# Two-layer adaLN network: gated mixing, causal attention, and 64-expert mixture layers

A Trainium2 kernel in Tile, and a series of changes to it. Each change is traced through the code, then its result is given.

The kernel takes 256 token rows through a gated mixing layer, a causal attention layer and, after each, a mixture of 64 experts plus a shared expert, with modulation vectors produced by `ada` and `kvada` blocks. Weights stream from HBM on the sync queue into tiles tagged `wa` and `wb`, held in three slots each in `wp` and two and one in the phase pool `own`, and `after()` keeps the loads in code order. `_plan` packs the experts of a layer into 58 blocks of 64 slots. Step `b` of `run` does `gate_up`, `act`, `flip` and `place` for block `b`, `down` for block `b - 1` and `scatter` for block `b - 2`, which adds into four PSUM banks `acc`. Data dependencies between tiles and the slot counts of each tag order the engines, and a runtime loop takes experts whose tokens exceed their capacity.

## The inputs

The reference program's inputs, by name, type and shape:

~~~text
x: float32 [1, 256, 1024]
c: float32 [1, 1024]
ada_w: float32 [2, 1024, 6144]
ada_b: float32 [2, 6144]
norm_mix: float32 [2, 1024]
norm_ffn: float32 [2, 1024]
a_w_in: float32 [1, 1024, 4096]
a_b_in: float32 [1, 4096]
a_ln_g: float32 [1, 2048]
a_ln_b: float32 [1, 2048]
a_w_s: float32 [1, 8, 128, 128]
a_b_s: float32 [1, 8, 128]
a_w_out: float32 [1, 2048, 1024]
kv_norm: float32 [1024]
kv_ada_w: float32 [1024, 2048]
kv_ada_b: float32 [2048]
kv_w_k: float32 [1024, 1024]
kv_w_v: float32 [1024, 1024]
b_w_q: float32 [1, 1024, 1024]
b_w_o: float32 [1, 1024, 1024]
moe_router: float32 [2, 1024, 64]
moe_bias: float32 [2, 64]
moe_w_gate: float32 [2, 64, 1024, 256]
moe_w_up: float32 [2, 64, 1024, 256]
moe_w_down: float32 [2, 64, 256, 1024]
sh_w_gate: float32 [2, 1024, 256]
sh_w_up: float32 [2, 1024, 256]
sh_w_down: float32 [2, 256, 1024]
final_norm: float32 [1024]
~~~

## The kernel

This version passes the check below. Parts that the changes do not touch are left out, as marked.

~~~python
from contextlib import ExitStack, nullcontext
import concourse.bass as bass
import concourse.tile as tile
from concourse import mybir
from concourse.bass import ds
from concourse._compat import with_exitstack
F32 = mybir.dt.float32
F32R = mybir.dt.float32r
BF16 = mybir.dt.bfloat16
I32 = mybir.dt.int32
AF = mybir.ActivationFunctionType
ALU = mybir.AluOpType
AX = mybir.AxisListType
P = 128
D = 1024
KT = 8
NE = 64
NJ = 96
RMS_EPS = 1e-6
LN_EPS = 1e-5
STATIC = (3, 3)
NPRE = 3
SDOWN = 2
LAG = 3.0
def _plan(s0):
    caps = [96] * s0
    n = NE - s0
    dyn = [160, 128, 128, 128] + [96] * 7 + [64] * 18
    dyn += [32] * (n - len(dyn))
    caps += dyn[:n]
    odd = [k for k in range(s0, NE) if caps[k] % 64]
    items = [[k] for k in range(s0, NE) if caps[k] % 64 == 0]
    first = [list(range(a, min(a + 2, s0))) for a in range(0, s0, 2)]
    for p in first:
        if len(p) == 1 and caps[p[0]] % 64:
            p.append(odd.pop())
    while odd:
        items.append([odd.pop(0)] + ([odd.pop()] if odd else []))
    cost = lambda p: sum(caps[k] for k in p) / 64 * 0.9 - len(p)
    items.sort(key=cost)
    last, items = items[:1], items[1:]
    seq = [k for p in first for k in p]
    lag = LAG + sum(cost(p) for p in first)
    while items:
        p = items.pop(-1 if lag <= 1.0 else 0)
        lag = max(0.0, lag + cost(p))
        seq += p
    seq += last[0]
    units = []
    blocks = []
    pend = None
    for k in seq:
        c = caps[k]
        base = 0
        while c - base >= 64:
            blocks.append([(k, base, 64)])
            base += 64
        if c - base:
            if pend is None:
                pend = (k, base, 32)
            else:
                blocks.append([pend, (k, base, 32)])
                pend = None
    if pend is not None:
        blocks.append([pend, None])
    for blk in blocks:
        if len(blk) == 1:
            k, base, _ = blk[0]
            units += [(k, base), (k, base + 32)]
        else:
            for s in blk:
                units.append((s[0], s[1]) if s else (NE + 1, 0))
    while len(units) % 8:
        units.append((NE + 1, 0))
    return caps, seq, blocks, units
PLANS = [_plan(s) for s in STATIC]
SAME = [STATIC.index(s) for s in STATIC]
NUS = [len(p[3]) for p in PLANS]
_TAB = {}
# ... lines 80 to 83 left out
    def add(name, a):
        nonlocal at
        a = np.broadcast_to(np.asarray(a, np.float32), (P, np.shape(a)[-1]))
        _TAB[name] = (at, a.shape[1])
        at += a.shape[1]
        cols.append(a)
# ... lines 90 to 109 left out
_TABV = _tab()
NTAB = _TABV.shape[1]
PK = {"c": (0, 8), "bu": (8, 16), "lng": (24, 16), "nmix0": (40, 8), "nffn0": (48, 8),
      "nmix1": (56, 8), "nffn1": (64, 8), "kvn": (72, 8),
      "adab0": (80, 32), "adab1": (112, 32), "kvab": (144, 16)}
NPK = 160
@with_exitstack
def tile_model(ctx: ExitStack, tc: tile.TileContext, A: dict, out: bass.AP):
    nc = tc.nc
    V, S, G, T = nc.vector, nc.scalar, nc.gpsimd, nc.tensor
    cst = ctx.enter_context(tc.tile_pool(name="cst", bufs=1))
    wp = ctx.enter_context(tc.tile_pool(name="wp", bufs=1))
    big = ctx.enter_context(tc.tile_pool(name="big", bufs=5))
    sb = ctx.enter_context(tc.tile_pool(name="sb", bufs=1))
    ps = ctx.enter_context(tc.tile_pool(name="ps", bufs=4, space=bass.MemoryType.PSUM))
    uid = [0]
    def nm(s):
        uid[0] += 1
        return f"{s}_{uid[0]}"
    def b8(shape=(P, KT, 256), dt=F32):
        return big.tile(list(shape), dt, tag="b8", name=nm("b8"))
    def s2(shape, dt=F32):
        return sb.tile(list(shape), dt, tag="s2", name=nm("s2"), bufs=6)
    def h1(shape, dt=F32):
        return sb.tile(list(shape), dt, tag="h1", name=nm("h1"), bufs=5)
    def sm(shape, dt=F32, tag="sm", bufs=5):
        return sb.tile(list(shape), dt, tag=tag, name=nm(tag), bufs=bufs)
    def g4(shape, dt=F32):
        return sb.tile(list(shape), dt, tag="g4", name=nm("g4"), bufs=2)
    def wk(shape=(P, 512), dt=F32):
        return ps.tile(list(shape), dt, tag="wk", name=nm("wk"), bufs=4)
    def accs():
        return [ps.tile([P, 512], F32, tag="acc", name=nm("acc"), bufs=4) for _ in range(4)]
    issued = []
    def after(back=1):
        return tc.issue_after(issued[-back]) if len(issued) >= back else nullcontext()
    def load_w(src, n=6144, xa=None, xb=None):
        wa = wb = None
        with after():
            if n >= 4096:
                wa = (xa or wp).tile([P, 4096], F32, tag="wa", name=nm("wa"), bufs=2 if xa else 3)
                ins = nc.sync.dma_start(wa, src[:, 0:4096])
            if n % 4096:
                wb = (xb or wp).tile([P, 2048], F32, tag="wb", name=nm("wb"), bufs=1 if xb else 3)
                ins = nc.sync.dma_start(wb, src[:, n - 2048:n])
        issued.append(ins.ins)
        return wa, wb
    def load_cols(src, i, n, k=KT):
        wa, wb = load_w(src[:, i * 6144:i * 6144 + n], n)
        if wa is not None:
            wa = wa.rearrange("p (k n) -> p k n", k=k)
        if wb is not None:
            wb = wb.rearrange("p (k n) -> p k n", k=k if k == KT else 2)
        return wa, wb
    nsplit = [0]
    def halves(src, pool, eng=None):
        a, b = src.shape[1], src.shape[2]
        t = pool.tile([P, 2, a, b], F32R, tag="scr", name=nm("scr"), bufs=4)
        S.copy(t[:, 0], src)
        nsplit[0] += 1
        (eng or (G if nsplit[0] % 4 == 0 else V)).tensor_tensor(t[:, 1], src, t[:, 0], ALU.subtract)
        return t
    def mm3(out, lhs, rhs, start, stop):
        T.matmul(out, lhs[0], rhs[0], start=start, stop=False, skip_group_check=True)
        T.matmul(out, lhs[0], rhs[1], start=False, stop=False, skip_group_check=True)
        T.matmul(out, lhs[1], rhs[0], start=False, stop=stop, skip_group_check=True)
    pk = cst.tile([P, NPK], F32, name="pk")
    nc.sync.dma_start(pk, A["pk"])
    xt = cst.tile([P, 2, D], F32, name="xt")
    tab = cst.tile([P, NTAB], F32, name="tab")
    def tb(name, rows=P):
        a, n = _TAB[name]
        return tab[0:rows, a:a + n]
    def pkc(name):
        a, n = PK[name]
        return pk[:, a:a + n]
    onesf = cst.tile([P, P], F32, name="onesf")
    G.memset(onesf, 1.0)
    ident = cst.tile([P, P], F32, name="ident")
    G.affine_select(ident, onesf, [[-1, P]], ALU.is_equal, 0.0, base=0, channel_multiplier=1)
    identb = cst.tile([P, P], BF16, name="identb")
    V.tensor_copy(identb, ident)
    onesb = cst.tile([P, P], BF16, name="onesb")
    G.memset(onesb, 1.0)
    c64b = cst.tile([P, NE], BF16, name="c64b")
    G.memset(c64b, 64.0)
    tri = cst.tile([P, P], BF16, name="tri")
    G.affine_select(tri, onesb, [[1, P]], ALU.is_ge, 0.0, base=0, channel_multiplier=-1)
    tris = cst.tile([NE, NE], BF16, name="tris")
    G.affine_select(tris, onesb[0:NE, 0:NE], [[1, NE]], ALU.is_gt, 0.0, base=0, channel_multiplier=-1)
    mhalf = cst.tile([P, 2], F32, name="mhalf")
    G.memset(mhalf, -0.5)
    pidxb = cst.tile([NE, 1], BF16, name="pidxb")
    G.iota(pidxb, [[0, 1]], base=0, channel_multiplier=1, allow_small_or_imprecise_dtypes=True)
    cs = cst.tile([P, KT], F32, name="cs")
    S.activation(cs, pkc("c"), AF.Silu)
    def ada_block(wsrc, biasT, i, dstT, nt=3, gate=None, quiet=False):
        wa, wb = load_w(wsrc, 6144 if nt == 3 else 4096)
        wav = wa.rearrange("p (k n) -> p k n", k=KT)
# ... lines 209 to 225 left out
        def part(c, n):
            return sa[:, c:c + n] if c < 512 else sb_[:, c - 512:c - 512 + n]
# ... lines 228 to 242 left out
    gb = cst.tile([16, 256], F32, name="gb")
    adaT = [cst.tile([P, 32], F32, name=f"adaT{l}") for l in range(2)]
    kvT = cst.tile([P, 16], F32, name="kvT")
    g1 = [None, None]
    g2 = [None, None]
    def ada(l, i, quiet=False):
        gate = {}
        for j in range(3):
            n = 3 * i + j - 16
            if n == 0:
                g1[l] = g4((P, D))
            if n == 4:
                g2[l] = g4((P, D))
            if n >= 0:
                gate[j] = (8 * l + n, (g1 if n < 4 else g2)[l][:, 256 * (n % 4):256 * (n % 4) + 256])
        return ada_block(A["wada"][l, i], pkc(f"adab{l}"), i, adaT[l], 3, gate, quiet)
    def kvada(i, quiet=False):
        n = 768 if i < 2 else 512
        return ada_block(A["wkva"][:, i * 6144:i * 6144 + n * 8], pkc("kvab"), i, kvT, n // 256, None, quiet)
    def scale_of(sc, norm, name):
        a = cst.tile([P, KT], F32, name=name)
        V.scalar_tensor_tensor(a, sc, 1.0, norm, ALU.add, ALU.mult)
        return a
    def pieces(x):
        return [x[:, q // 2, 512 * (q % 2):512 * (q % 2) + 512] for q in range(4)]
# ... lines 268 to 283 left out
    def normed(xs):
        rt = b8((P, 2, D))
        r = rstd_of(xs, rt)
        ro = pieces(rt)
        for q in (0, 2, 1, 3):
            if q < 2:
                V.tensor_scalar(ro[q], xs[q], r[:, 0:1], None, ALU.mult)
            else:
                S.activation(ro[q], xs[q], AF.Copy, scale=r[:, 1:2])
        return rt, r
    def keep(xs):
        for q, o in enumerate(pieces(xt)):
            (V.tensor_copy if q % 2 else S.copy)(o, xs[q])
    def transposed(rt, tags=("wk",) * 4):
        o = []
        for c2 in range(KT // 2):
            pt = ps.tile([P, 2, 256], F32, tag=tags[c2], name=nm(tags[c2]), bufs=4)
            for cc in range(2):
                for tt in range(2):
                    c = 2 * c2 + cc
                    T.transpose(pt[:, cc, tt * P:(tt + 1) * P], rt[:, tt, c * P:(c + 1) * P], ident)
                o.append(pt[:, cc, :])
        return o
    def feature_major(rt, a, b):
        o = b8()
        for c, pt in enumerate(transposed(rt)):
            if c % 2 == 0:
                V.tensor_scalar(o[:, c, :], pt, a[:, c:c + 1], b[:, c:c + 1], ALU.mult, ALU.add)
            else:
                S.activation(o[:, c, :], pt, AF.Identity, bias=b[:, c:c + 1], scale=a[:, c:c + 1])
        return o
    def feature_major_halves(rt, mods, outs, tags=("wk",) * 4):
        pts = transposed(rt, tags)
        for (hi, lo), (a, b) in zip(outs, mods):
            for c, pt in enumerate(pts):
                S.activation(hi[:, c, :], pt, AF.Identity, bias=b[:, c:c + 1], scale=a[:, c:c + 1])
                t = h1((P, 256))
                V.scalar_tensor_tensor(t, pt, a[:, c:c + 1], hi[:, c, :], ALU.mult, ALU.subtract)
                V.tensor_scalar(lo[:, c, :], t, b[:, c:c + 1], None, ALU.add)
    def project_T(w, src, ep, pool):
        for q in range(w.shape[2] // P):
            h = halves(w[:, :, q * P:(q + 1) * P], pool)
            pu = wk((P, 256))
            for k in range(KT):
                mm3(pu, [h[:, 0, k, :], h[:, 1, k, :]], [src[0][:, k, :], src[1][:, k, :]], k == 0, k == KT - 1)
            ep(q, pu)
    def project(w, src, ep, pool, banks=None):
        for q in range(w.shape[2] // 256):
            pv = [wk((P, 256)) for _ in range(2)]
            for kh in range(2):
                h = halves(w[:, 4 * kh:4 * kh + 4, q * 256:(q + 1) * 256], pool)
                for tt in range(2):
                    for k in range(4):
                        kk = 4 * kh + k
                        c = slice(tt * P, (tt + 1) * P)
                        mm3(pv[tt], [src[0][:, kk, c], src[1][:, kk, c]], [h[:, 0, k, :], h[:, 1, k, :]], kk == 0, kk == KT - 1)
            for tt in range(2):
                ep(q, tt, pv[tt])
    def residual(x, acc, g):
        tmp = []
        for q in range(4):
            tmp.append(s2((P, 512)))
            hs = slice(512 * (q % 2), 512 * (q % 2) + 512)
            V.tensor_tensor(tmp[q], acc[q], g[:, hs], ALU.mult)
        for q, eng in enumerate((V, V, V, V)):
            xs = x[:, q // 2, 512 * (q % 2):512 * (q % 2) + 512]
            eng.tensor_tensor(xs, xs, tmp[q], ALU.add)
    def moe(l, own, xs, inps, quiet):
        def om(shape, dt=F32, tag="sm", bufs=5):
            return own.tile(list(shape), dt, tag=tag, name=nm(tag), bufs=bufs)
        caps, seq, blocks, units = PLANS[l]
        NU = len(units)
# ... lines 356 to 445 left out
        slotU = om([P, 2, NU], tag="slotU", bufs=1)
        V.tensor_tensor(slotU, psu, tb(f"base{SAME[l]}").unsqueeze(1).to_broadcast([P, 2, NU]), ALU.subtract)
        wsel = om([P, 2, NE])
        wsum = om([P, 2], tag="t1", bufs=8)
        for tt in range(2):
            V.scalar_tensor_tensor(wsel[:, tt, :], cr[:, tt, :], -2.5e38, sc[:, tt, :], ALU.is_lt, ALU.mult,
                                   accum_out=wsum[:, tt:tt + 1])
        wrec = om([P, 2], tag="t1", bufs=8)
        V.reciprocal(wrec, wsum)
        for tt in range(2):
            V.tensor_scalar(wsel[:, tt, :], wsel[:, tt, :], wrec[:, tt:tt + 1], 2.5, ALU.mult, ALU.mult)
        pgt = wk((NE, 256))
        for tt in range(2):
            T.transpose(pgt[:, tt * P:(tt + 1) * P], wsel[:, tt, :], ident)
        GT = om([NE, 256], tag="GT", bufs=1)
        S.copy(GT, pgt)
        pgu = wk((P, 2, NU))
        for tt in range(2):
            T.matmul(pgu[:, tt, :], GT[:, tt * P:(tt + 1) * P], puf, start=True, stop=True)
        gu = om([P, 2, NU, 2], F32R, tag="gu", bufs=1)
        V.tensor_copy(gu[:, :, :, 0], pgu)
        V.tensor_tensor(gu[:, :, :, 1], pgu, gu[:, :, :, 0], ALU.subtract)
        capc = om([NE, 1], tag="t1", bufs=8)
        jk2 = om([NE, NE])
        V.scalar_tensor_tensor(jk2, pr, 1.0, tb(f"caps{SAME[l]}", NE), ALU.mult, ALU.mult, accum_out=capc)
        exc = om([NE, 1], tag="t1", bufs=8)
        V.tensor_tensor(exc, cnt, capc, ALU.subtract)
        ovf = om([NE, 1], tag="t1", bufs=8)
        jk3 = om([NE, 4], tag="t2", bufs=6)
        V.tensor_scalar(jk3, tb("m64", NE), exc, 0.0, ALU.is_lt, ALU.add, accum_out=ovf)
# ... lines 476 to 479 left out
        T.matmul(pv[:, 1:2], onesb[0:NE, 0:NE], ovb, start=True, stop=True)
        ost = om([NE, 2], tag="t1", bufs=8)
        V.tensor_copy(ost, pv)
        ints = om([1, NJ + 1], I32, tag="ints", bufs=1)
        V.tensor_copy(ints[:, NJ:NJ + 1], ost[0:1, 1:2])
        tj = om([NE, NJ])
        V.tensor_scalar(tj, tb("iota", NE)[:, 0:NJ], ost[:, 0:1], None, ALU.subtract)
        inb = om([NE, NJ])
        V.tensor_scalar(inb, tj, 0.0, None, ALU.is_ge)
        ohj = om([NE, NJ], tag="ohj", bufs=1)
        V.scalar_tensor_tensor(ohj, tj, ovf, inb, ALU.is_lt, ALU.mult)
        bmj = om([NE, NJ], tag="bmj", bufs=1)
        V.tensor_scalar(tj, tj, 64.0, capc, ALU.mult, ALU.add)
        V.tensor_tensor(bmj, tj, ohj, ALU.mult)
        pe = wk((1, NJ))
        ohjb = om([NE, NJ], BF16, tag="ohjb", bufs=1)
        V.tensor_copy(ohjb, ohj)
        T.matmul(pe, pidxb, ohjb, start=True, stop=True)
        V.tensor_copy(ints[:, 0:NJ], pe)
        ends = [f() for f in quiet[:NPRE]]
        swa, swb = load_w(A["wsh"][l], 6144, None if l else own, None if l else own)
        swa = swa.rearrange("p (k n) -> p k n", k=KT)
        ends += [f() for f in quiet[NPRE:]]
        weights = {}
        gate = g2[l]
        def gated(wb):
            w = wb.rearrange("p (k n) -> p k n", k=2)
            G.tensor_tensor(w, w, gate.unsqueeze(1).to_broadcast([P, 2, D]), ALU.mult)
            return w
        def get_w(k):
            while k not in weights:
                kk = seq[len(weights)]
                if kk < STATIC[l]:
                    src = A["wexp"][l * NE + kk]
                else:
                    with after(3):
                        e = nc.sync.value_load(order[0:1, kk:kk + 1], min_val=0, max_val=NE - 1)
                    src = A["wexp"][ds(e + l * NE, 1)].rearrange("o p n -> p (o n)")
                n = len(weights)
                wa, wb = load_w(src, 6144, own if n % 5 in (2, 4) else None, own if n % 4 == 3 else None)
                weights[kk] = (wa.rearrange("p (k n) -> p k n", k=KT), gated(wb))
            return weights[k]
        acc = []
        def begin():
            acc.extend(accs())
            for q, x in enumerate(pieces(xt)):
                T.matmul(acc[q], ident, x, start=True, stop=True, skip_group_check=True)
        def shared_down():
            for k in range(2):
                for tt in range(2):
                    for hf in range(2):
                        T.matmul(acc[2 * tt + hf], hid[:, k, tt * P:(tt + 1) * P], swb[:, k, hf * 512:(hf + 1) * 512],
                                 start=False, stop=True, skip_group_check=True)
        groups = {}
        def prep(g):
            u0 = 8 * g
            oh = om([P, 2, 256], F32R, tag="oh", bufs=1)
            V.tensor_tensor(oh.rearrange("p t (u i) -> p t u i", i=32),
                            slotU[:, :, u0:u0 + 8].unsqueeze(3).to_broadcast([P, 2, 8, 32]),
                            tb("iota")[:, 1:33].unsqueeze(1).unsqueeze(1).to_broadcast([P, 2, 8, 32]), ALU.is_equal)
            pu = om([NE, 8, 32], BF16, tag="pu", bufs=2)
            V.tensor_scalar(pu, tb(f"rk{SAME[l]}", NE)[:, u0:u0 + 8].unsqueeze(2).to_broadcast([NE, 8, 32]),
                            rank, None, ALU.is_equal)
            pw = wk((P, 2, 8))
# ... lines 544 to 548 left out
            wm = om([P, 2, 8], tag="t2", bufs=6)
            V.tensor_tensor(wm, pw, tb("wmask").unsqueeze(1).to_broadcast([P, 2, 8]), ALU.mult)
            wr = om([P, 2], tag="t1", bufs=8)
            V.tensor_reduce(wr, wm, AX.X, ALU.add)
            ws = om([P, 2, 2], tag="ws", bufs=3)
# ... lines 554 to 556 left out
        def gather(g, c):
            oh, pu, ws, hg = groups[g]
            pg = wk((P, 2, 256))
            for cc in range(2):
                d = 2 * c + cc
                n = 0
                for tt in range(2):
                    for half in (rh, rl):
                        T.matmul(pg[:, cc, :], half[:, tt, d * P:(d + 1) * P], oh[:, tt, :], start=(n == 0), stop=(n == 3))
                        n += 1
            V.tensor_scalar(hg[:, 2 * c, :], pg[:, 0, :], sc2[:, 2 * c:2 * c + 1], sh2[:, 2 * c:2 * c + 1], ALU.mult, ALU.add)
            S.activation(hg[:, 2 * c + 1, :], pg[:, 1, :], AF.Identity, bias=sh2[:, 2 * c + 1:2 * c + 2],
                         scale=sc2[:, 2 * c + 1:2 * c + 2])
        def gate_up(hsrc, segs):
            pg = wk((P, 256))
            for k in range(KT):
                for q in range(2):
                    for a, n, w in segs:
                        T.matmul(pg[64 * q + a:64 * q + a + n, :], hsrc(k, a, a + n), w[0][:, k, q * 256:(q + 1) * 256],
                                 start=(k == 0), stop=(k == KT - 1))
            return pg
        def act(pg, wcol):
            hd = h1((P, 256))
            S.activation(hd[64:128, :], pg[0:64, :], AF.Silu)
            V.scalar_tensor_tensor(hd[64:128, :], pg[64:128, :], wcol, hd[64:128, :], ALU.mult, ALU.mult)
            return hd
        def flip(hd):
            pt = wk((P, 2, 64))
            for k in range(2):
                T.transpose(pt[:, k, :], hd[64:128, k * P:(k + 1) * P], ident[64:128, 64:128])
            ht = om([P, 2, 64], tag="ht", bufs=2)
            S.copy(ht, pt)
            return ht
        def down(ht, segs):
            py = wk()
            for k in range(2):
                for q in range(2):
                    for a, n, w in segs:
                        T.matmul(py[64 * q + a:64 * q + a + n, :], ht[:, k, a:a + n], w[1][:, k, q * 512:(q + 1) * 512],
                                 start=(k == 0), stop=(k == 1))
            t0 = s2((P, 512), F32R)
            S.copy(t0[0:64, :], py[0:64, :])
            V.tensor_tensor(t0[64:128, :], py[0:64, :], t0[0:64, :], ALU.subtract)
            t1 = s2((P, 512), F32R)
            S.copy(t1[64:128, :], py[64:128, :])
            V.tensor_tensor(t1[0:64, :], py[64:128, :], t1[64:128, :], ALU.subtract)
            return t0, t1
        def place(pu, idx):
            pp = wk((P, 256))
            for q in range(2):
                T.matmul(pp[64 * q:64 * q + 64, :], pu, slotT, start=True, stop=True)
            st = h1((P, 256), F32R)
            V.tensor_scalar(st, pp, idx, None, ALU.is_equal)
            return st
        def scatter(st, t01):
            for tt in range(2):
                for hf in range(2):
                    T.matmul(acc[2 * tt + hf], st[:, tt * P:(tt + 1) * P], t01[hf], start=False, stop=True,
                             skip_group_check=True)
        def segs_of(b):
            blk = blocks[b]
            if len(blk) == 1:
                return [(0, 64, get_w(blk[0][0]))]
            if blk[1] is None:
                return [(0, 64, get_w(blk[0][0]))]
            return [(0, 32, get_w(blk[0][0])), (32, 32, get_w(blk[1][0]))]
        ng = NU // 8
        prep(0)
        for c in range(4):
            gather(0, c)
        hid = g4((P, 2, 256))
        for f in range(2):
            pg = ps.tile([P, 2, 256], F32, tag="acc", name=nm("acc"), bufs=4)
            for q in range(2):
                for k in range(KT):
                    T.matmul(pg[:, q, :], swa[:, k, q * 256 + f * P:q * 256 + (f + 1) * P], hT[:, k, :],
                             start=(k == 0), stop=(k == KT - 1))
            sg = h1((P, 256))
            S.activation(sg, pg[:, 0, :], AF.Silu)
            V.tensor_tensor(hid[:, f, :], pg[:, 1, :], sg, ALU.mult)
        for f in ends:
            f()
        swb = gated(swb)
        def run(b0, b1):
            st_ht, st_y, st_s = {}, {}, {}
            segs = {}
            for b in range(b0, b1 + 2):
                if b < b1:
                    g, j = divmod(b, 4)
                    if j == 0 and g + 1 < ng:
                        prep(g + 1)
                    segs[b] = segs_of(b)
                    hg = groups[g][3]
                    pg = gate_up(lambda k, a0, a1: hg[:, k, j * 64 + a0:j * 64 + a1], segs[b])
                    hd = act(pg, groups[g][2][64:128, j // 2, j % 2:j % 2 + 1])
                if b0 <= b - 1 < b1:
                    st_y[b - 1] = down(st_ht.pop(b - 1), segs[b - 1])
                if b < b1:
                    st_ht[b] = flip(hd)
                    i0, _ = _TAB[f"idx{SAME[l]}"]
                    st_s[b] = place(groups[g][1][:, 2 * j:2 * j + 2, :].rearrange("e u i -> e (u i)"),
                                    tab[:, i0 + b:i0 + b + 1])
                if b0 <= b - 2 < b1:
                    scatter(st_s.pop(b - 2), st_y.pop(b - 2))
                if b < b1 and g + 1 < ng:
                    gather(g + 1, j)
                if b == 1:
                    begin()
                if b == SDOWN:
                    shared_down()
        nov = nc.values_load(ints[0:1, NJ:NJ + 1], min_val=0, max_val=NJ)
        run(0, nblk)
        issued.clear()
        with tc.If(nov > 0):
            with tc.For_i(0, nov, 1) as iv:
                e = nc.sync.value_load(ints[0:1, ds(iv, 1)], min_val=0, max_val=NE - 1)
                wa, wb = load_w(A["wexp"][ds(e + l * NE, 1)].rearrange("o p n -> p (o n)"), 6144, own, own)
                w = (wa.rearrange("p (k n) -> p k n", k=KT), gated(wb))
                oc = om([NE, 2], tag="t1", bufs=8)
                V.tensor_copy(oc[:, 0:1], ohj[:, ds(iv, 1)])
                V.tensor_copy(oc[:, 1:2], bmj[:, ds(iv, 1)])
                ob = om([NE, NE], BF16, tag="ob", bufs=1)
                V.tensor_copy(ob, oc[:, 0:1].to_broadcast([NE, NE]))
                bb = om([NE, P], BF16, tag="bb", bufs=1)
                V.tensor_copy(bb, oc[:, 1:2].to_broadcast([NE, P]))
                pq = wk((P, 8))
                for tt in range(2):
                    T.matmul(pq[:, tt:tt + 1], slotT[:, tt * P:(tt + 1) * P], ob[:, 0:1], start=True, stop=True)
                    T.matmul(pq[:, 2 + tt:3 + tt], GT[:, tt * P:(tt + 1) * P], oc[:, 0:1], start=True, stop=True)
                T.matmul(pq[:, 4:5], bb, onesb[0:NE, 0:1], start=True, stop=True)
                q5 = om([P, 8], tag="q5", bufs=1)
                V.tensor_copy(q5[:, 0:5], pq[:, 0:5])
                V.tensor_scalar(q5[:, 0:2], q5[:, 0:2], q5[:, 4:5], None, ALU.subtract)
                gr2 = om([P, 2, 2], F32R, tag="gr2", bufs=1)
                V.tensor_copy(gr2[:, :, 0], q5[:, 2:4])
                V.tensor_tensor(gr2[:, :, 1], q5[:, 2:4], gr2[:, :, 0], ALU.subtract)
                oh = s2((P, 2, 2, 64), F32R)
                for tt in range(2):
                    V.tensor_scalar(oh[:, tt], tb("iota")[:, 1:65].unsqueeze(1).to_broadcast([P, 2, 64]), q5[:, tt:tt + 1],
                                    None, ALU.is_equal)
                pw = wk((P, 2))
                for tt in range(2):
                    T.matmul(pw, oh[:, tt].rearrange("p r i -> p (r i)"), gr2[:, tt, :], start=(tt == 0), stop=(tt == 1))
                wc = om([P, 1], tag="t1", bufs=8)
                V.tensor_reduce(wc, pw, AX.X, ALU.add)
                hg = s2((P, KT, 64))
                for d in range(KT):
                    pg = wk((P, 64))
                    n = 0
# ... lines 706 to 710 left out
                sg = [(0, 64, w)]
                pg = gate_up(lambda k, a0, a1: hg[:, k, a0:a1], sg)
                y = down(flip(act(pg, wc[64:128, :])), sg)
                ic = om([P, 1], tag="t1", bufs=8)
                V.tensor_tensor(ic, tb("half"), q5[:, 4:5], ALU.add)
                scatter(place(ob, ic), y)
        issued.clear()
        return acc
    def phase(name):
        return tc.tile_pool(name=name, bufs=1, reuse_waits="tile")
    later = [lambda i=i: ada(0, i) for i in range(3, 8)]
    later += [lambda: kvada(0)]
    begun = []
    def fill(n=1):
        for f in begun:
            f()
        begun[:] = [f() for f in later[:n]]
        del later[:n]
    with phase("pb") as pool:
        ends = [ada(0, 0)]
# ... lines 731 to 735 left out
        wT = pool.tile([P, 8, P], F32, tag="wT", name="wT")
# ... lines 737 to 740 left out
        hT = [pool.tile([P, KT, 256], F32R, tag="hh", name=nm("hh"), bufs=2) for _ in range(2)]
# ... lines 742 to 758 left out
        def u_out(c, pu):
            S.activation(uT[c // 8][:, c % 8, :], pu, AF.Gelu_apprx_tanh, bias=pkc("bu")[:, c:c + 1])
# ... lines 761 to 770 left out
        for i in range(3):
            for w in load_cols(A["win"][:, 16384:], i, 6144 if i < 2 else 4096):
                if w is None:
                    continue
                n = w.shape[2]
                bv = s2((P, n))
                nc.sync.dma_start(bv, A["bv"][:, c:c + n].to_broadcast([P, n]))
                def v_out(q, tt, pv):
                    dst = v[tt][:, c + q * 256:c + q * 256 + 256]
                    V.tensor_tensor(dst, pv, bv[:, q * 256:q * 256 + 256], ALU.add)
                    S.activation(dst, dst, AF.Gelu_apprx_tanh)
                project(w, hT, v_out, pool)
                c += n
            fill()
        for tt in range(2):
            st = pool.tile([P, 4, 6], F32, tag="bn", name=nm("bn"), bufs=2)
            for q in range(4):
                V.bn_stats(st[:, q, :], v[tt][:, q * 512:(q + 1) * 512])
            mv = sm([P, 2], tag="t1", bufs=8)
            V.bn_aggr(mv, st)
            rs = sm([P, 1], tag="t1", bufs=8)
            V.tensor_scalar(rs, mv[:, 1:2], LN_EPS, None, ALU.add)
            rs2 = sm([P, 1], tag="t1", bufs=8)
            G.tensor_tensor(rs2, rs, mhalf[:, 0:1], ALU.pow)
            V.tensor_scalar(v[tt], v[tt], mv[:, 0:1], rs2, ALU.subtract, ALU.mult)
        acc = accs()
        dc = 0
        for i in range(3):
            wa, wb = load_cols(A["wout"], i, 6144 if i < 2 else 4096, 4)
            for q in range(6 if wb is not None else 4):
                w = wa[:, q:q + 1, :] if q < 4 else wb[:, q - 4:q - 3, :]
                pp = wk((P, 2, P))
                for tt in range(2):
                    T.matmul(pp[:, tt, :], v[tt][:, dc * P:(dc + 1) * P], wT[:, dc // 2, :], start=True, stop=True)
                u = uT[dc // 8][:, dc % 8, :]
                sv = h1((P, 2, P))
                V.scalar_tensor_tensor(sv, pp, pkc("lng")[:, dc:dc + 1], t2[:, dc:dc + 1, :].to_broadcast([P, 2, P]),
                                       ALU.mult, ALU.add)
                V.tensor_tensor(u, u, sv.rearrange("p a b -> p (a b)"), ALU.mult)
                y = s2((P, 2, 256), F32R)
                S.copy(y[:, 0, :], u)
                V.tensor_tensor(y[:, 1, :], u, y[:, 0, :], ALU.subtract)
                h = halves(w, pool)
                for tt in range(2):
                    for hf in range(2):
                        cs_ = slice(tt * P, (tt + 1) * P)
                        ns_ = slice(hf * 512, (hf + 1) * 512)
                        mm3(acc[2 * tt + hf], [y[:, 0, cs_], y[:, 1, cs_]], [h[:, 0, 0, ns_], h[:, 1, 0, ns_]],
                            dc == 0, dc == 15)
                dc += 1
            fill()
        fill(0)
        residual(xt, acc, g1[0])
    def qkvo(i):
        return load_cols(A["wqkvo"], i, 6144 if i < 5 else 2048)
    with phase("pm0") as own:
        acc = moe(0, own, pieces(xt), False, [lambda i=i: kvada(i, True) for i in (1, 2)] + [lambda i=i: ada(1, i, True) for i in range(3)])
    got = [qkvo(i) for i in range(3)]
    with phase("pe") as pool:
        later += [lambda i=i: ada(1, i) for i in range(3, 7)]
        scm = scale_of(adaT[1][:, 8:16], pkc("nmix1"), "scm1")
        sck = scale_of(kvT[:, 8:16], pkc("kvn"), "sck")
        rt, _ = normed(acc)
        hk = [b8(dt=F32R) for _ in range(2)]
        hq = [pool.tile([P, KT, 256], F32R, tag="hh", name=nm("hh"), bufs=2) for _ in range(2)]
        keep(acc)
        feature_major_halves(rt, [(sck, kvT[:, 0:8]), (scm, adaT[1][:, 0:8])], [hk, hq], ("wk", "wk", "acc", "acc"))
        msk = sm([P, P], tag="msk", bufs=1)
        G.memset(msk, 0.0)
        G.affine_select(msk, msk, [[-1, P]], ALU.is_ge, -1.0e30, base=0, channel_multiplier=1)
        kT = b8()
        vt = b8((P, 2, D))
        def k_out(c, pu):
            S.copy(kT[:, c, :], pu)
        def v_out(c, tt, pv):
            (V.tensor_copy if tt else S.copy)(vt[:, tt, c:c + 256], pv)
        project_T(got[0][0], hk, k_out, pool)
        project_T(got[0][1], hk, lambda q, pu: k_out(4 + q, pu), pool)
        fill()
        project_T(got[1][0][:, :, 0:256], hk, lambda q, pu: k_out(6 + q, pu), pool)
        project(got[1][0][:, :, 256:512], hk, lambda q, tt, pv: v_out(0, tt, pv), pool)
        project(got[1][1], hk, lambda q, tt, pv: v_out(256, tt, pv), pool)
        fill()
        project(got[2][0], hk, lambda q, tt, pv: v_out(512 + 256 * q, tt, pv), pool)
        oT = (b8(dt=F32R), b8(dt=F32R))
        def ac(shape):
            return ps.tile(list(shape), F32, tag="acc", name=nm("acc"), bufs=4)
        def queries(pu):
            qT = s2((P, 2, 256))
            G.memset(qT[64:128, 0, :], 0.0)
            G.memset(qT[0:64, 1, :], 0.0)
            V.tensor_scalar(qT[0:64, 0, :], pu[0:64, :], 0.125, None, ALU.mult)
            S.activation(qT[64:128, 1, :], pu[64:128, :], AF.Copy, scale=0.125)
            return qT
        def soft(hp, qT):
            pms = []
            for par in range(2):
                sx = ac((P, 384))
                T.matmul(sx[:, 0:128], qT[:, par, 0:128], kT[:, hp, 0:128], start=True, stop=True)
                T.matmul(sx[:, 128:384], qT[:, par, 128:256], kT[:, hp, :], start=True, stop=True)
                pm = pool.tile([P, 384], F32, tag="pm", name=nm("pm"), bufs=4)
                sv = sx.rearrange("p (a b) -> p a b", b=P)
                V.tensor_tensor(sv[:, 0:3:2, :], sv[:, 0:3:2, :], msk.unsqueeze(1).to_broadcast([P, 2, P]), ALU.add)
                mx = sm([P, 2], tag="t1", bufs=8)
                V.tensor_reduce(mx[:, 0:1], sx[:, 0:128], AX.X, ALU.max, negate=True)
                V.tensor_reduce(mx[:, 1:2], sx[:, 128:384], AX.X, ALU.max, negate=True)
                sums = sm([P, 2], tag="t1", bufs=8)
                S.activation(pm[:, 0:128], sx[:, 0:128], AF.Exp, bias=mx[:, 0:1], accum_out=sums[:, 0:1])
                S.activation(pm[:, 128:384], sx[:, 128:384], AF.Exp, bias=mx[:, 1:2], accum_out=sums[:, 1:2])
                rc = sm([P, 2], tag="t1", bufs=8)
                V.reciprocal(rc, sums)
                V.tensor_scalar(pm[:, 0:128], pm[:, 0:128], rc[:, 0:1], None, ALU.mult)
                V.tensor_scalar(pm[:, 128:384], pm[:, 128:384], rc[:, 1:2], None, ALU.mult)
                pms.append(pm)
            return pms
        def mix(hp, pms):
            pts = []
            for pm in pms:
                tp = wk((P, 384))
                for q in range(3):
                    T.transpose(tp[:, q * P:(q + 1) * P], pm[:, q * P:(q + 1) * P], ident)
                pT = s2((P, 384))
                S.copy(pT, tp)
                pts.append(pT)
            po = wk((P, 256))
            for par in range(2):
                h = 2 * hp + par
                o = po[64 * par:64 * par + 64, :]
                T.matmul(o, vt[:, 0, h * 64:h * 64 + 64], pts[par][:, 0:256], start=True, stop=False)
                T.matmul(o[:, 128:256], vt[:, 1, h * 64:h * 64 + 64], pts[par][:, 256:384], start=False, stop=True)
            S.copy(oT[0][:, hp, :], po)
            V.tensor_tensor(oT[1][:, hp, :], po, oT[0][:, hp, :], ALU.subtract)
        asked, ready = [], []
        def attend(hp, pu):
            if pu is not None:
                asked.append((hp, queries(pu)))
            if len(ready) and hp > 1:
                mix(*ready.pop(0))
            if asked and asked[0][0] < hp:
                ready.append((asked[0][0], soft(*asked[0])))
                del asked[0]
        project_T(got[2][1], hq, attend, pool)
        fill()
        wa, wb = qkvo(3)
        project_T(wa, hq, lambda q, pu: attend(2 + q, pu), pool)
        fill()
        project_T(wb, hq, lambda q, pu: attend(6 + q, pu), pool)
        wa, wb = qkvo(4)
        fill(0)
        _, wc = qkvo(5)
        attend(8, None)
        attend(9, None)
        acc = accs()
        for q, x in enumerate(pieces(xt)):
            T.matmul(acc[q], ident, x, start=True, stop=True, skip_group_check=True)
        c = 0
        for w in (wa, wb, wc):
            for q in range(w.shape[2] // 256):
                hf, off = divmod(c, 512)
                for kh in range(2):
                    wq = w[:, 4 * kh:4 * kh + 4, q * 256:(q + 1) * 256]
                    G.tensor_tensor(wq, wq, g1[1][:, c:c + 256].unsqueeze(1).to_broadcast([P, 4, 256]), ALU.mult)
                    h = halves(wq, pool, V)
                    for tt in range(2):
                        for k in range(4):
                            cs_ = slice(tt * P, (tt + 1) * P)
                            mm3(acc[2 * tt + hf][:, off:off + 256], [oT[0][:, 4 * kh + k, cs_], oT[1][:, 4 * kh + k, cs_]],
                                [h[:, 0, k, :], h[:, 1, k, :]], False, True)
                c += 256
    with phase("pm1") as own:
        acc = moe(1, own, acc, True, [lambda: ada(1, 7, True)])
    fn = b8((P, D))
    nc.sync.dma_start(fn, A["fnorm"].to_broadcast([P, D]))
    yt = b8((P, 2, D))
    r = rstd_of(acc, yt)
    yo = pieces(yt)
    for q in range(4):
        c = slice(512 * (q % 2), 512 * (q % 2) + 512)
        V.scalar_tensor_tensor(yo[q], acc[q], r[:, q // 2:q // 2 + 1], fn[:, c], ALU.mult, ALU.mult)
        nc.sync.dma_start(out[q // 2 * P:(q // 2 + 1) * P, c], yo[q])
def _layout(inputs):
    import numpy as np
    f = {k: np.asarray(v) for k, v in inputs.items()}
    def cols(v):
        return np.ascontiguousarray(v.reshape(-1, P).T)
    def kmajor(w):
        return w.reshape(-1, P, w.shape[1]).transpose(1, 0, 2)
    def split(w, parts):
        t = kmajor(w)
        o, a = [], 0
        for n in parts:
            o.append(t[:, :, a:a + n].reshape(P, -1))
            a += n
        return np.ascontiguousarray(np.concatenate(o, axis=1))
# ... lines 965 to 988 left out
    def expert(g, u, d):
        gu = np.concatenate([kmajor(g), kmajor(u)], axis=2).reshape(P, -1)
        return np.concatenate([gu, kmajor(d).reshape(P, -1)], axis=1)
# ... lines 992 to 999 left out
def kernel(**inputs):
# ... lines 1001 to 1005 left out
    A = {k: nc.dram_tensor(f"in_{k}_dram", v.shape, mybir.dt.from_np(v.dtype), kind="ExternalInput").ap()
         for k, v in lay.items()}
    o = nc.dram_tensor("out_0_dram", (256, D), F32, kind="ExternalOutput").ap()
# ... lines 1009 to 1013 left out
~~~

## The check

Each version is built for the chip and then run in the instruction-level simulator with its race detector on. The run must end, and the outputs must be finite and agree with the reference within bounds. A version can fail by a data race (a PSUM bank conflict among them), a semaphore race, a deadlock, NaN or inf, wrong values, a read of memory that it has not written, or a refusal by the build. The simulator fills memory that was never written with NaN and refuses most reads of bytes that still belong to an earlier tile. Tile gives a tile its slot at its first write; tiles of one tag take their slots in the order in which the code first writes them, while other ready work may be reordered; a deadlock over slots is found when the kernel is built.

## Change 1, to the kernel above

This one passes the check and is taken as given; a later change starts from it.

~~~diff
--- before.py
+++ after.py
@@ -516,7 +516,7 @@
                         e = nc.sync.value_load(order[0:1, kk:kk + 1], min_val=0, max_val=NE - 1)
                     src = A["wexp"][ds(e + l * NE, 1)].rearrange("o p n -> p (o n)")
                 n = len(weights)
-                wa, wb = load_w(src, 6144, own if n % 5 in (2, 4) else None, own if n % 4 == 3 else None)
+                wa, wb = load_w(src, 6144, own if n % 5 in (2, 4 - l) else None, own if n % 4 == 3 - l else None)
                 weights[kk] = (wa.rearrange("p (k n) -> p k n", k=KT), gated(wb))
             return weights[k]
         acc = []
@@ -608,10 +608,10 @@
             st = h1((P, 256), F32R)
             V.tensor_scalar(st, pp, idx, None, ALU.is_equal)
             return st
-        def scatter(st, t01):
+        def scatter(st, t01, start=False):
             for tt in range(2):
                 for hf in range(2):
-                    T.matmul(acc[2 * tt + hf], st[:, tt * P:(tt + 1) * P], t01[hf], start=False, stop=True,
+                    T.matmul(acc[2 * tt + hf], st[:, tt * P:(tt + 1) * P], t01[hf], start=start, stop=True,
                              skip_group_check=True)
         def segs_of(b):
             blk = blocks[b]
@@ -910,7 +910,7 @@
                 ready.append((asked[0][0], soft(*asked[0])))
                 del asked[0]
         project_T(got[2][1], hq, attend, pool)
-        fill()
+        fill(2)
         wa, wb = qkvo(3)
         project_T(wa, hq, lambda q, pu: attend(2 + q, pu), pool)
         fill()
~~~

## Change 2, to the kernel above

~~~diff
--- before.py
+++ after.py
@@ -20,7 +20,8 @@
 LN_EPS = 1e-5
 STATIC = (3, 3)
 NPRE = 3
-SDOWN = 2
+SDOWN = 6
+SRES = 24
 LAG = 3.0
 def _plan(s0):
     caps = [96] * s0
~~~

The change moves `shared_down` from step 2 of the block loop to step 6 and adds a constant `SRES` that nothing printed reads. Two things are to be checked: whether layer 0's `swb` gives up the single `wb` slot of `own` without waiting for work that needs the next tile there, and whether the `acc` matmuls of `shared_down` still follow `begin` and precede every reader of `acc`.

In layer 0 `swb` is loaded with `own`, whose `wb` tag has `bufs=1`. `_plan` starts `seq` with 0, 1, 2, 63, so expert 63 is `n` = 3 and `n % 4 == 3` sends its `wb` to that same slot. Block 4 is experts 2 and 63; its `down` runs at step 5 and its `scatter` at step 6, in a line that stands before `if b == SDOWN:`.

The circle closes over that one slot. Expert 63's `wb` waits for `swb` to be released. `swb` is released by `shared_down`, which at step 6 writes the `acc` banks after block 4's `scatter`. That `scatter` waits for block 4's `down`, and `down` reads expert 63's `wb`. `after()` queues the `wa` of `n` = 4 behind the stuck load, so block 5's `gate_up` cannot write its `wk` tile and later `wk` tiles stand behind it. Group 1's `pu` and group 2's `oh` stay held, and `prep(3)` waits too.

`begin` at step 1 still precedes `shared_down`, and readers of `acc` follow `run`; the slots alone stop the build.

Verdict: it deadlocks.

Result: the version deadlocked.

~~~text
DeadlockException: Deadlock detected!
Tile wb_437_2776 (needed by I-2777, InstDMACopy from kernel.py::155) is waiting for a slot of tag 'wb' of pool 'pm0' (bufs=1); all of that tag's slots are held by wb_341_2262.
Tile pu_491_3173 (needed by I-3174, InstTensorScalarPtr from kernel.py::542) is waiting for a slot of tag 'pu' of pool 'pm0' (bufs=2); all of that tag's slots are held by pu_376_2485, pu_430_2750.
Tile oh_490_3171 (needed by I-3172, InstTensorTensor from kernel.py::538) is waiting for a slot of tag 'oh' of pool 'pm0' (bufs=1); all of that tag's slots are held by oh_429_2748.
If the tiles on a line above must be live at the same time, raise bufs= for their tag or give some of them another tag.
  line 1010, in kernel: with tile.TileContext(nc) as tc:
~~~

## Change 3, on top of change 1

~~~diff
--- before.py
+++ after.py
@@ -20,7 +20,8 @@
 LN_EPS = 1e-5
 STATIC = (3, 3)
 NPRE = 3
-SDOWN = 2
+SDOWN = 4
+SRES = 24
 LAG = 3.0
 def _plan(s0):
     caps = [96] * s0
@@ -520,10 +521,9 @@
                 weights[kk] = (wa.rearrange("p (k n) -> p k n", k=KT), gated(wb))
             return weights[k]
         acc = []
-        def begin():
-            acc.extend(accs())
+        def residual():
             for q, x in enumerate(pieces(xt)):
-                T.matmul(acc[q], ident, x, start=True, stop=True, skip_group_check=True)
+                T.matmul(acc[q], ident, x, start=False, stop=True, skip_group_check=True)
         def shared_down():
             for k in range(2):
                 for tt in range(2):
@@ -657,13 +657,15 @@
                     st_s[b] = place(groups[g][1][:, 2 * j:2 * j + 2, :].rearrange("e u i -> e (u i)"),
                                     tab[:, i0 + b:i0 + b + 1])
                 if b0 <= b - 2 < b1:
-                    scatter(st_s.pop(b - 2), st_y.pop(b - 2))
+                    if b == 2:
+                        acc.extend(accs())
+                    scatter(st_s.pop(b - 2), st_y.pop(b - 2), b == 2)
                 if b < b1 and g + 1 < ng:
                     gather(g + 1, j)
-                if b == 1:
-                    begin()
                 if b == SDOWN:
                     shared_down()
+                if b == SRES:
+                    residual()
         nov = nc.values_load(ints[0:1, NJ:NJ + 1], min_val=0, max_val=NJ)
         run(0, nblk)
         issued.clear()
@@ -827,7 +829,7 @@
         acc = moe(0, own, pieces(xt), False, [lambda i=i: kvada(i, True) for i in (1, 2)] + [lambda i=i: ada(1, i, True) for i in range(3)])
     got = [qkvo(i) for i in range(3)]
     with phase("pe") as pool:
-        later += [lambda i=i: ada(1, i) for i in range(3, 7)]
+        later += [lambda i=i: ada(1, i) for i in range(3, 8)]
         scm = scale_of(adaT[1][:, 8:16], pkc("nmix1"), "scm1")
         sck = scale_of(kvT[:, 8:16], pkc("kvn"), "sck")
         rt, _ = normed(acc)
@@ -938,7 +940,7 @@
                                 [h[:, 0, k, :], h[:, 1, k, :]], False, True)
                 c += 256
     with phase("pm1") as own:
-        acc = moe(1, own, acc, True, [lambda: ada(1, 7, True)])
+        acc = moe(1, own, acc, True, [])
     fn = b8((P, D))
     nc.sync.dma_start(fn, A["fnorm"].to_broadcast([P, D]))
     yt = b8((P, 2, D))
~~~

The change starts `acc` with the first `scatter`, adds `xt` at step 24, moves `shared_down` to step 4, and moves the last `ada` block of layer 1 into phase `pe`. Two things are to be checked: whether a `start=True` matmul is the first write over the whole of each `acc` bank, and whether the `fill` calls finish all five `ada` blocks before `moe` reads `g2[1]`.

At `b == 2`, `acc.extend(accs())` makes four `[P, 512]` F32 tiles, one 2 KiB bank each, and `scatter` writes `acc[2 * tt + hf]` once for each of the four pairs with `start` true. Each matmul takes 128 columns of `st` and 512 of `t01[hf]`, hence all partitions and the full bank. The Trainium skill ("PSUM — Partial Sum Buffer") says such a first matmul clears the bank's bits and overwrites. All later `scatter` calls, `shared_down` at step 4 and the local `residual` at step 24 of 58 blocks add with `start=False`. In layer 0 `shared_down` follows block 2's `scatter`, which needs experts `n` = 0 and 1 and, through the `wk` order behind block 3's `gate_up`, the `wa` of `n` = 2, all loaded ahead of `n` = 3, so `swb` leaves `own` before block 4's `down` needs `n` = 3. In layer 1 `swb` stays in `wp`, and `n` = 3 and 4 take the `wb` slots of `n` = 0 and 1 after block 2's `down`.

The two printed `fill()` lines of phase `pb` run three times each, enough for six entries, so `later` in `pe` holds just the five added there. The calls there take 1, 1, 2 and 1, each first closing what was begun, and `fill(0)` closes `ada(1, 7)`. Gate pieces 4 to 7 of `g2[1]` are therefore written before `moe(1, own, acc, True, [])`.

Verdict: it passes the check.

Result: the version passed the check.

## Change 4, to the kernel above

~~~diff
--- before.py
+++ after.py
@@ -938,7 +938,7 @@
                                 [h[:, 0, k, :], h[:, 1, k, :]], False, True)
                 c += 256
     with phase("pm1") as own:
-        acc = moe(1, own, acc, True, [lambda: ada(1, 7, True)])
+        acc = moe(1, own, acc, True, [])
     fn = b8((P, D))
     nc.sync.dma_start(fn, A["fnorm"].to_broadcast([P, D]))
     yt = b8((P, 2, D))
~~~

The change passes an empty list to the second `moe` call in place of the one holding `ada(1, 7, True)`. Two things are to be checked: whether every column of `g2[1]` that `gated` reads is still written by some `ada` call, and whether `moe` needs nothing else from that block, with `quiet` and `ends` empty.

`ada` gives part `j` of block `i` the gate piece `n = 3 * i + j - 16`, and pieces 4 to 7 go to `g2[l]` at column `256 * (n % 4)`. For layer 1, `ada(1, 6)` creates `g2[1]` and supplies piece 4, columns 0 to 255. Pieces 5, 6 and 7, columns 256 to 1023, belong to `i` = 7. The first `moe` call holds `i` = 0 to 2 and `later` holds 3 to 6, so no call with `i` = 7 is left.

In layer 1 `gate = g2[l]`, and the first reader is `swb = gated(swb)`, which multiplies by all 1024 columns. Tag `g4` has two slots, used before by `g1[0]`, `g2[0]`, layer 0's `hid` and `g1[1]`. The 768 unwritten columns thus still belong to an earlier `g4` tile, and the read of `g2[1]` is refused there.

The empty list itself is harmless: both slices of `quiet` are empty and the loop over `ends` does nothing. The 32 columns of `adaT[1]` are pieces 0 to 15, which come from `i` up to 5.

Verdict: it reads memory that it has not written, or goes out of bounds.

Result: the version read memory that it had not written, or went out of bounds.

~~~text
RuntimeError: Attempt to read data for sbuf tensor g4_1396_8543 (id: 933) accessed memory that's potentially conflicting with
  - g4_133_1119 (line 138, id: 110)
~~~

## Change 5, to the kernel above

~~~diff
--- before.py
+++ after.py
@@ -499,13 +499,9 @@
         ends = [f() for f in quiet[:NPRE]]
         swa, swb = load_w(A["wsh"][l], 6144, None if l else own, None if l else own)
         swa = swa.rearrange("p (k n) -> p k n", k=KT)
+        swb = swb.rearrange("p (k n) -> p k n", k=2)
         ends += [f() for f in quiet[NPRE:]]
         weights = {}
-        gate = g2[l]
-        def gated(wb):
-            w = wb.rearrange("p (k n) -> p k n", k=2)
-            G.tensor_tensor(w, w, gate.unsqueeze(1).to_broadcast([P, 2, D]), ALU.mult)
-            return w
         def get_w(k):
             while k not in weights:
                 kk = seq[len(weights)]
@@ -517,8 +513,9 @@
                     src = A["wexp"][ds(e + l * NE, 1)].rearrange("o p n -> p (o n)")
                 n = len(weights)
                 wa, wb = load_w(src, 6144, own if n % 5 in (2, 4) else None, own if n % 4 == 3 else None)
-                weights[kk] = (wa.rearrange("p (k n) -> p k n", k=KT), gated(wb))
+                weights[kk] = (wa.rearrange("p (k n) -> p k n", k=KT), wb.rearrange("p (k n) -> p k n", k=2))
             return weights[k]
+        gate = g2[l]
         acc = []
         def begin():
             acc.extend(accs())
@@ -594,12 +591,16 @@
                     for a, n, w in segs:
                         T.matmul(py[64 * q + a:64 * q + a + n, :], ht[:, k, a:a + n], w[1][:, k, q * 512:(q + 1) * 512],
                                  start=(k == 0), stop=(k == 1))
+            yg = s2((P, 512))
+            for q in range(2):
+                V.tensor_tensor(yg[64 * q:64 * q + 64, :], py[64 * q:64 * q + 64, :],
+                                gate[64 * q:64 * q + 64, 512 * q:512 * q + 512], ALU.mult)
             t0 = s2((P, 512), F32R)
-            S.copy(t0[0:64, :], py[0:64, :])
-            V.tensor_tensor(t0[64:128, :], py[0:64, :], t0[0:64, :], ALU.subtract)
+            S.copy(t0[0:64, :], yg[0:64, :])
+            V.tensor_tensor(t0[64:128, :], yg[0:64, :], t0[0:64, :], ALU.subtract)
             t1 = s2((P, 512), F32R)
-            S.copy(t1[64:128, :], py[64:128, :])
-            V.tensor_tensor(t1[0:64, :], py[64:128, :], t1[64:128, :], ALU.subtract)
+            S.copy(t1[64:128, :], yg[64:128, :])
+            V.tensor_tensor(t1[0:64, :], yg[64:128, :], t1[64:128, :], ALU.subtract)
             return t0, t1
         def place(pu, idx):
             pp = wk((P, 256))
@@ -636,7 +637,7 @@
             V.tensor_tensor(hid[:, f, :], pg[:, 1, :], sg, ALU.mult)
         for f in ends:
             f()
-        swb = gated(swb)
+        G.tensor_tensor(swb, swb, gate.unsqueeze(1).to_broadcast([P, 2, D]), ALU.mult)
         def run(b0, b1):
             st_ht, st_y, st_s = {}, {}, {}
             segs = {}
@@ -671,7 +672,7 @@
             with tc.For_i(0, nov, 1) as iv:
                 e = nc.sync.value_load(ints[0:1, ds(iv, 1)], min_val=0, max_val=NE - 1)
                 wa, wb = load_w(A["wexp"][ds(e + l * NE, 1)].rearrange("o p n -> p (o n)"), 6144, own, own)
-                w = (wa.rearrange("p (k n) -> p k n", k=KT), gated(wb))
+                w = (wa.rearrange("p (k n) -> p k n", k=KT), wb.rearrange("p (k n) -> p k n", k=2))
                 oc = om([NE, 2], tag="t1", bufs=8)
                 V.tensor_copy(oc[:, 0:1], ohj[:, ds(iv, 1)])
                 V.tensor_copy(oc[:, 1:2], bmj[:, ds(iv, 1)])
~~~

The change stops multiplying expert down weights by `gate`, multiplies the result of `down` into a new tile `yg` instead, and keeps one in-place multiply for `swb`. Two things are to be checked: whether each half of `py` meets the `gate` columns of its own output half, and whether six `s2` slots suffice with three tiles per `down` while earlier `t0` and `t1` await `scatter`.

In `down`, rows `64 * q` to `64 * q + 63` of `py` hold output columns `q * 512` to `q * 512 + 511`. The new multiply pairs those rows with `gate[64 * q:64 * q + 64, 512 * q:512 * q + 512]`, the same columns. `gate` holds one row repeated over the partitions: it scaled weight rows before, and `residual` applies such a tile to token rows. Scaling an output column equals scaling that column of the weights, so each expert carries one factor. `swb` keeps its one multiply, placed after the loop over `ends`, and `run` follows it, so every gate column is written. Each multiply into `yg` takes one PSUM input and one SBUF input.

Tag `s2` has six slots. When `down` of block `b - 1` runs at step `b`, `t0` and `t1` of block `b - 2` are live, and `yg`, `t0`, `t1` make five. Tiles of block `b` then reuse those of block `b - 2`, which `scatter` releases at step `b`, before `down` of block `b` at step `b + 1`. The overflow loop holds `oh`, `hg` and these three, also five.

Verdict: it passes the check.

Result: the version passed the check.

## Change 6, on top of change 5

~~~diff
--- before.py
+++ after.py
@@ -637,7 +637,6 @@
             V.tensor_tensor(hid[:, f, :], pg[:, 1, :], sg, ALU.mult)
         for f in ends:
             f()
-        G.tensor_tensor(swb, swb, gate.unsqueeze(1).to_broadcast([P, 2, D]), ALU.mult)
         def run(b0, b1):
             st_ht, st_y, st_s = {}, {}, {}
             segs = {}
~~~

The change removes the in-place multiply of `swb` by `gate` that stood after the loop over `ends`. Two things are to be checked: whether the shared expert's contribution reaches `acc` with exactly one factor of `gate`, and whether `shared_down` still reads `swb` only after its load has landed and before its slot is reused.

`shared_down` multiplies `hid` by `swb[:, k, hf * 512:(hf + 1) * 512]` and adds straight into `acc[2 * tt + hf]`. Neither `hid`, made from `swa` and `hT`, nor the matmul involves `gate`. In the version it starts from, `down` applies `gate` to routed experts through `yg`, but the shared expert does not pass through `down`. Its one factor came from the removed `G.tensor_tensor(swb, swb, ...)`.

After the change `swb` goes from its load through `rearrange`, which only changes the view, to `shared_down`. The shared contribution therefore reaches `acc` with no factor of `gate`, while the routed experts carry one. This happens in both layers, and layer 0's `acc` is the input of the attention phase, so the error also spreads to later values.

The ordering at the second place is intact. `shared_down` at step 2 depends on the load of `swb`. In layer 0 the next tile of the single `own` slot is `n` = 3, which needs `swb` released and is first read at step 5. All data is present and finite, but the output values are wrong.

Verdict: it gives wrong values.

Result: the version gave wrong values.

~~~text
output 0 (1, 256, 1024): relative error 1.053e+00 (under 2e-2 is asked for); farthest at (0, 9, 403): -5.4988908767700195 for -25.032394409179688
~~~

## Change 7, on top of change 3

~~~diff
--- before.py
+++ after.py
@@ -20,7 +20,7 @@
 LN_EPS = 1e-5
 STATIC = (3, 3)
 NPRE = 3
-SDOWN = 4
+SDOWN = 6
 SRES = 24
 LAG = 3.0
 def _plan(s0):
~~~

The change moves `shared_down` from step 4 of the block loop to step 6. Two things are to be checked: whether layer 0's `swb` can leave the single `wb` slot of `own` before any `scatter` ordered ahead of `shared_down` needs the next tile of that slot, and whether the `wb` slots of `wp` suffice in layer 1 while `swb` is held longer.

Layer 0 loads `swb` from `own`, where `wb` has one slot, and `n % 4 == 3 - l` gives the next tile of that slot to `n` = 3. `seq` begins 0, 1, 2, 63, so that tile is expert 63's, and block 4 is the pair 2 and 63. At step 6 the order in the code is block 4's `scatter` and then `shared_down`, both writing the four `acc` banks that block 0's `scatter` started.

So `shared_down` waits for block 4's `scatter`; that needs `t0` and `t1` from block 4's `down`; `down` needs expert 63's `wb`; its load needs the slot of `swb`; and `swb` is held until `shared_down` has read it. One slot, held and wanted inside the same circle, stops the build. The loads behind it stop too, block 5's `gate_up` holds up the `wk` order, and `prep(3)` finds both `pu` slots and the single `oh` taken.

Layer 1 would hold: `swb`, `n` = 0 and `n` = 1 fill `wp`, block 2's `down` frees two slots for `n` = 3 and 4, and block 4's `down` frees one for `n` = 5.

Verdict: it deadlocks.

Result: the version deadlocked.

~~~text
DeadlockException: Deadlock detected!
Tile wb_437_2772 (needed by I-2773, InstDMACopy from kernel.py::155) is waiting for a slot of tag 'wb' of pool 'pm0' (bufs=1); all of that tag's slots are held by wb_341_2262.
Tile pu_491_3169 (needed by I-3170, InstTensorScalarPtr from kernel.py::541) is waiting for a slot of tag 'pu' of pool 'pm0' (bufs=2); all of that tag's slots are held by pu_376_2485, pu_430_2746.
Tile oh_490_3167 (needed by I-3168, InstTensorTensor from kernel.py::537) is waiting for a slot of tag 'oh' of pool 'pm0' (bufs=1); all of that tag's slots are held by oh_429_2744.
If the tiles on a line above must be live at the same time, raise bufs= for their tag or give some of them another tag.
  line 1011, in kernel: with tile.TileContext(nc) as tc:
~~~

## Change 8, on top of change 3

~~~diff
--- before.py
+++ after.py
@@ -20,7 +20,7 @@
 LN_EPS = 1e-5
 STATIC = (3, 3)
 NPRE = 3
-SDOWN = 4
+SDOWN = 6
 SRES = 24
 LAG = 3.0
 def _plan(s0):
@@ -517,7 +517,7 @@
                         e = nc.sync.value_load(order[0:1, kk:kk + 1], min_val=0, max_val=NE - 1)
                     src = A["wexp"][ds(e + l * NE, 1)].rearrange("o p n -> p (o n)")
                 n = len(weights)
-                wa, wb = load_w(src, 6144, own if n % 5 in (2, 4 - l) else None, own if n % 4 == 3 - l else None)
+                wa, wb = load_w(src, 6144, own if n % 5 in (2, 4 - l) else None, own if n and n % 4 == 2 * l else None)
                 weights[kk] = (wa.rearrange("p (k n) -> p k n", k=KT), gated(wb))
             return weights[k]
         acc = []
~~~

The change moves `shared_down` from step 4 to step 6 and changes which experts take their `wb` tile from `own`, by a test on `n` and `l`. Two things are to be checked: whether no `scatter` that precedes `shared_down` on `acc` needs a `wb` tile waiting for layer 0's `swb`, and whether the remaining `wb` tiles find `wp` slots freed by work that can already run.

In layer 0 the test `n and n % 4 == 2 * l` sends `n` = 4, 8, 12 to `own`, behind `swb`; `n` keeps `n` = 0 out. At step 6 `shared_down` follows the `scatter` of block 4, whose experts are `n` = 2 and 3, both in `wp`. `n` = 4 belongs to block 5, whose `scatter` comes at step 7. `after()` holds the `wa` of `n` = 5 behind the waiting `wb` of `n` = 4, but the first matmul of block 5's `gate_up` uses the `wa` of `n` = 4, loaded earlier. Its `wk` tile is therefore first written, and block 4's `down` gets the next one. Block 4's `scatter` and `shared_down` run, and `swb` is released.

In `wp`, `n` = 3 and 5 take the slots of 0 and 1 after block 2's `down`, and 6 and 7 those of 2 and 3 after block 4's. In layer 1 `own` serves `n` = 2, 6, 10. `swb` stays in `wp`; 3 and 4 follow 0 and 1, 5 follows 3 after block 4's `down`, and 7 takes the slot of `swb` after `shared_down` or of 4 after block 5's `down`, neither of which needs it.

Verdict: it passes the check.

Result: the version passed the check.
